# A change to a kernel

A Trainium2 kernel in raw Bass. Each change is traced through the code before it is run; then its result is given, and at the end why.

## The inputs

From the reference program:

~~~python
D_MODEL = 1024
BATCH = 1
SEQ = 256
DEPTH = 2
HEAD_DIM = 64
N_HEADS = 4
BRANCH_WIDTH = N_HEADS * HEAD_DIM
N_BRANCHES = 4
Q_BLOCK = 128
RMS_EPS = 1e-6
DSW_PATTERNS = ((128, 1), (512, 4), (2048, 16))
MLA_Q_RANK = 192
MLA_KV_RANK = 128
MLA_NOPE_DIM = 64
MLA_ROPE_DIM = 32
MLA_V_DIM = 64
ROPE_THETA = 10000.0
NSA_CMP_BLOCK = 32
NSA_CMP_STRIDE = 16
NSA_CMP_HIDDEN = 128
NSA_SEL_BLOCK = 64
NSA_TOP_N = 16
NSA_WINDOW = 512
NSA_KV_DIM = 64
NSA_FORCE_SCORE = 1e9
N_ALIBI_HEADS = 8
D_IN = sum(w for _, w in IN_SPLITS)
N_MIXERS = 2
N_ATTN_LAYERS = (DEPTH + 1) // 2
N_RWKV_LAYERS = DEPTH // 2
DA_HEADS = 8
DA_HEAD_DIM = D_MODEL // (2 * DA_HEADS)
DA_QBLOCK = 128
RMS_EPS_2 = 1e-5
RW_HEAD = 64
RW_HEADS = D_MODEL // RW_HEAD
RW_DECAY_LORA = max(32, int(round(1.8 * D_MODEL ** 0.5 / 32)) * 32)
RW_AAA_LORA = max(32, int(round(1.8 * D_MODEL ** 0.5 / 32)) * 32)
RW_MV_LORA = max(32, int(round(1.3 * D_MODEL ** 0.5 / 32)) * 32)
RW_GN_EPS = 64e-5
MOE_GROUPS = 4
def setup_inputs(seed=0):
    out = dict(first_inputs(seed))
    for name, value in second_inputs(seed + 1).items():
        if name != "x":
            out[name + "_2"] = value
    return out
def setup_inputs(seed=0):
    import zlib
    import numpy as np
    out = dict(_drawn_inputs(seed))
    spreads = {}
    factors = {'mla_q_norm': 7.563,
     'mla_kv_norm': 4.418,
     'nsa_b1': 8.0,
     'nsa_b2': 6.786,
     'b_merge': 8.0,
     'attn_subln_g_2': 6.259,
     'rw_w1_2': 8.0,
     'rw_w2_2': 8.0,
     'rw_a0_2': 5.66,
     'rw_k_k_2': 8.0,
     'rw_k_a_2': 7.034,
     'rw_lnx_g_2': 22.492,
     'rw_lnx_b_2': 24.318,
     'moe_rg_b_2': 8.0,
     'moe_re_b_2': 8.0}
    for name, (base, spread) in spreads.items():
        noise = np.random.default_rng([zlib.crc32(name.encode()), seed]).standard_normal(out[name].shape)
        drawn = base * np.exp(spread * noise) if base else spread * noise
        out[name] = __import__('jax').numpy.asarray(drawn.astype(out[name].dtype))
    for name, factor in factors.items():
        out[name] = (out[name] * factor).astype(out[name].dtype)
    return out
~~~

## The kernel

This version passes the check below. Parts that the changes do not touch are left out, as marked.

~~~python
import math
from contextlib import ExitStack
import numpy as np
import concourse.bass as bass
from concourse import mybir
F = mybir.dt.float32
ALU = mybir.AluOpType
ACT = mybir.ActivationFunctionType
AX = mybir.AxisListType.X
ADD, SUB, MUL, MAX, MIN = ALU.add, ALU.subtract, ALU.mult, ALU.max, ALU.min
P = 128
S = 256
D = 1024
NT = 2
KT = 8
L1 = 2
RING = 4
MORE = 4
SPARE = 1
# ... lines 20 to 22 left out
OWN = 5400
NEG = -1e30
E = 32
# ... lines 26 to 39 left out
        for tt in range(NT):
# ... lines 41 to 43 left out
    per_tile("bc", np.stack([np.where(dist >= 0, -sl_c[h] * dist, NEG) for h in HORD]))
# ... lines 45 to 50 left out
    for tt in range(NT):
# ... lines 52 to 97 left out
    def name(self, name):
        assert not self.known or self.at[name] == self.n, (name, self.at[name], self.n)
        self.at[name] = self.n
# ... lines 101 to 110 left out
    engine = None
# ... lines 112 to 120 left out
class Slots:
# ... lines 122 to 125 left out
        self.next, self.free, self.held, self.late = 0, [()] * len(self.tiles), set(), set()
# ... lines 127 to 134 left out
        old, self.free[i] = self.free[i], free
        self.of[name] = i
        return self.tiles[i], old
    def last(self, name):
# ... lines 139 to 152 left out
def bc(ap, shape):
    return ap.to_broadcast(shape)
def flat(a):
    return a.rearrange("p k s -> p (k s)")
def two(p, w):
    return p.rearrange("p (a n) -> p a n", a=2)[:, :, 0:w]
def u3(a):
    return a.rearrange("p (u n) -> p u n", n=64)
def at_(u):
    return u % 2 * 8 + u // 2
def blk_of(a, c, u):
    return a[64 * c:64 * c + 64, u * 64:(u + 1) * 64]
# ... lines 165 to 173 left out
def memory(nc, T, out, ctx):
# ... lines 175 to 181 left out
    m.dve, m.act, m.pool, m.pe = Done(sem("dve_done")), Done(sem("act_done")), Done(sem("pool_done")), Done(sem("pe_done"))
    m.engines = (m.dve, m.act, m.pool, m.pe)
    m.ps = Slots([ctx.enter_context(nc.psum_tensor(f"ps{i}", [P, 1024], F))[:, :] for i in range(4)])
# ... lines 185 to 195 left out
    m.hb = sb("hb", 2 * D).rearrange("p (t d) -> p t d", t=NT)
    m.hT = sb("hT", 2 * D).rearrange("p (k s) -> p k s", k=KT)
    m.mT = sb("mT", 2 * D).rearrange("p (k s) -> p k s", k=KT)
    m.small, m.small_at, m.small_next = sb("small", 256), {}, 0
    arena = m.arena = sb("arena", 21868)
# ... lines 201 to 206 left out
    tab = m.tab = {}
# ... lines 208 to 211 left out
        tab[k] = m.tcom[:, o:o + tabs[k].shape[1]]
# ... lines 213 to 235 left out
        tab[k] = carve(tabs[k].shape[1])
# ... lines 237 to 247 left out
    f.qT, f.kT = (carve(512).rearrange("p (j s) -> p j s", j=2) for _ in range(2))
# ... lines 249 to 263 left out
    f.rT, f.ksd, f.kwd = carve(256), carve(256), carve(256)
# ... lines 265 to 275 left out
    at[0] = OWN
    d.qT, d.kT = (carve(2048).rearrange("p (h s) -> p h s", h=8) for _ in range(2))
    d.v = carve(2048).rearrange("p (t n) -> p t n", t=NT)
    d.Sb, d.Pb, d.PTb = ([carve(512), carve(1024)] for _ in range(3))
    d.S2, d.P2 = ([carve(512), carve(1024)] for _ in range(2))
    at[0] = 0
    e = m.moe = Memory()
    e.acc = m.mT.rearrange("p k s -> p (k s)").rearrange("p (t d) -> p t d", t=NT)
# ... lines 284 to 293 left out
    e.hid = [m.hb[:, a, :] for a in range(2)]
    e.x2 = m.hb[:, 0, :]
    e.gu2, e.yb2 = [tab["cz0"], tab["cz1"][:, 0:512]], [m.hb[:, 1, 0:512], tab["cz1"][:, 512:1024]]
    own = [m.hb[:, 1, 512 + 256 * i:768 + 256 * i] for i in range(2)] + [carve(256), tab["cz1"][:, 0:256]]
    e.hs2, e.sg2 = ([b.rearrange("p (k a n) -> p k a n", k=4, a=2) for b in own[i::2]] for i in range(2))
# ... lines 299 to 302 left out
    assert at[0] <= OWN
    at[0] = OWN
# ... lines 305 to 315 left out
    r.Lc = big()
# ... lines 317 to 322 left out
    assert at[0] <= OWN
    at[0] = OWN
    r.kT = big()
    r.own = [arena[:, at[0] + 1024 * i:at[0] + 1024 * i + 1024] for i in range(2)]
    r.xx = big()
    r.rT, r.kk, r.aT = (big() for _ in range(3))
    r.vt = carve(2048).rearrange("p (t n) -> p t n", t=NT)
    r.own += [arena[:, at[0] + 1024 * i:at[0] + 1024 * i + 1024] for i in range(4)]
# ... lines 331 to 336 stand in the diff
    return m
def tensor_program(t, m):
    pe, act, dve, pool = m.pe, m.act, m.dve, m.pool
    tab, idn, hT, x = m.tab, m.idn, m.hT, m.x
    ps = m.ps
    ps.restart()
    def mm(lst, name=None):
        for n, (o, l, r, first, last) in enumerate(lst):
            i = t.matmul(o, l, r, start=first, stop=last, skip_group_check=True)
            if n == len(lst) - 1:
                i.then_inc(*pe.one(name))
    def mm_on(lst):
        for o, l, r, first, last in lst:
            t.matmul(o, l, r, start=first, stop=last, skip_group_check=True)
    def mm_to(lst, count, name):
        for n, (o, l, r, first, last) in enumerate(lst):
            i = t.matmul(o, l, r, start=first, stop=last, skip_group_check=True)
            if n == len(lst) - 1:
                i.then_inc(*pe.to(count, name))
    def tr(lst, name=None):
        for n, (o, a, e) in enumerate(lst):
# ... lines 358 to 360 left out
    def tile(name, *free):
        p, old = ps.take(name, *free)
        for engine, done in old:
            t.wait_ge(*engine(done))
        return p
    def proj_T(w, rhs, nk, outs):
        return [(o, w[:, k, c], rhs[:, k, :], k == 0, k == nk - 1) for o, c in outs for k in range(nk)]
    def proj_tok(lhs, w, nk, o, c):
        return [(o[i], lhs[:, k, i * P:(i + 1) * P], w[:, k, c], k == 0, k == nk - 1) for i in range(NT) for k in range(nk)]
    def tile_T(name, src, i):
        p = tile(name, (act, name + " out a"), (dve, name + " out b"))
        tr([(p[:, k * P:(k + 1) * P], src[:, i, k * P:(k + 1) * P], idn) for k in range(KT)], name)
    def head(p, h):
        return p[64 * (h % 2):64 * (h % 2) + 64, S * (h // 2):S * (h // 2) + S]
    def attn(T, score, vals, *ready):
# ... lines 376 to 388 left out
        def values():
            p = tile(f"{T} pv", (dve, f"{T} o"))
            for i in (1, 0):
                t.wait_ge(*act(f"{T} pt{i}"))
            mm([(head(p, h)[:, s * P:S], vals(h, s), m.PT[s][:, HORD.index(h), :], s == 0, s == 1)
                for k in range(2) for s in range(2) for h in (2 * k, 2 * k + 1)], f"{T} pv")
        return scores, turned, values
# ... lines 396 to 400 left out
    def first_layer(l):
        f, L = m.first, f"l{l} "
        qT, kT, v, gates = f.qT, f.kT, f.v, []
# ... lines 404 to 501 left out
        scores, turned, values = attn(L + "a", score_qk(qT, lambda hh, j: kT[64 * hh:64 * hh + 64, j]), place(v),
# ... lines 503 to 548 left out
        scores, turned, values = attn(L + "s", score_qk(f.qTc, lambda hh, j: f.ksd[64 * hh:64 * hh + 64, :]), lambda h, s: f.vs[:, s, :],
# ... lines 550 to 583 left out
        scores, turned, values = attn(L + "w", score_qk(f.qTc, lambda hh, j: f.kwd[64 * hh:64 * hh + 64, :]), lambda h, s: f.vw[:, s, :],
# ... lines 585 to 594 left out
        for s in range(2):
            w = S - s * P
            p = tile(L + f"d z{s}", (dve, L + f"d z{s}"))
            t.wait_ge(*act(L + "d kT"))
# ... lines 599 to 654 left out
        for half in halves:
# ... lines 656 to 674 left out
    def diff_attention():
# ... lines 676 to 690 left out
        def proj_v(half, i, ks=range(KT)):
# ... lines 692 to 711 left out
        def values(g, i):
            n = f"da{g}{i} "
            p = tile(n + "pv", (act, n + "o"))
            t.wait_ge(*act(n + "pt"))
            t.wait_ge(*act(f"da v{g // 2}"))
            lst = []
            for hl in range(2):
                for s in range(i + 1):
                    c, h = hl * (i + 1) + s, 2 * g + hl
                    lst.append((p[:, hl * P:(hl + 1) * P], d.PTb[i][:, c * P:(c + 1) * P], d.v[:, s, h * P:(h + 1) * P], s == 0, s == i))
            mm(lst, n + "pv")
# ... lines 723 to 728 left out
        def out(i, half, halves=range(2)):
            product("da", d.oT, i, range(4 * half, 4 * half + 4), act(f"da oT{i}{half} out a"), dve(f"da oT{i}{half} out b"), halves=halves)
# ... lines 731 to 781 left out
    def moe(l):
# ... lines 783 to 832 left out
        def several(pr, before, R):
# ... lines 834 to 861 left out
            dst = (psum[0][:, 512:1024], psum[1][:, 0:512], psum[1][:, 512:1024])
# ... lines 863 to 1022 left out
        ps.free = [((dve, M + "experts"), (act, M + "experts"))] * 2 + [((dve, M + "end"), (act, M + "experts"))] * 2
# ... lines 1024 to 1030 left out
    def rwkv():
        r = m.rw
        B = blocks(m)
# ... lines 1034 to 1040 left out
        def proj(name, ready, src, halves=range(2)):
# ... lines 1042 to 1062 left out
        mm([o for k in range(KT) for o in ((p[0:64, 0:256], lv[:, k, 0:64], r.xb[:, k, :], k == 0, k == 7),
                                           (p[64:128, 512:768], lv[:, k, 64:128], r.xc[:, k, :], k == 0, k == 7))], "rw wa")
        for half in range(2):
# ... lines 1066 to 1073 left out
        sq3 = flat(r.gt).rearrange("p (k s) -> p k s", k=KT)
# ... lines 1075 to 1099 left out
        t.wait_ge(*dve("rw rk"))
        mm([(p[32 * (k % 4):32 * (k % 4) + 32, 512 * (k // 4):512 * (k // 4) + 256], tab["hnd32"], r.xa[:, k, :], True, True)
            for k in range(KT)], "rw bon")
        def values(half):
            n = f"rw v{half}"
            p = tile(n, (act, n))
            o3 = p.rearrange("p (t n) -> p t n", t=NT)
            t.wait_ge(*m.w.landed(n))
            t.wait_ge(*dve("rw mix2"))
            mm(proj_tok(r.xc, wcols(m.w(n), KT, 512), KT, [o3[:, i, :] for i in range(NT)], slice(0, 512)), n)
        def pair(i, n, lhs, rhs):
            name = f"rw{i} {n}"
            p = tile(name, (dve, name + " out"))
# ... lines 1113 to 1129 stand in the diff
            mm([(blk_of(p, c, u), blk_of(B[i]["Y"], c, u), tab["i64"][64 * c:64 * c + 64, :], True, True) for u in range(16) for c in range(2)], name)
        def tokens(i, n, src):
            name = f"rw{i} {n}"
            p = tile(name, (act, name))
            tr([(p[:, k * P:(k + 1) * P], src[:, k, i * P:(i + 1) * P], idn) for k in range(KT)], name)
# ... lines 1135 to 1174 stand in the diff
        for i in range(NT):
# ... lines 1176 to 1235 stand in the diff
        def oT(i, half):
            name = f"rw oT{i}{half}"
            p = tile(name, (act, name + " out"))
# ... lines 1239 to 1250 stand in the diff
        seen(1, (0, 1))
        for i in range(NT):
            for half in range(2):
                oT(i, half)
                product("rw", r.oT, i, range(4 * half, 4 * half + 4), act(f"rw oT{i}{half} out"))
        join("rw", 1, range(NT))
    t.wait_ge(*pool("zeros"))
    mm([(ps.tiles[3][:, 0:256], m.mT[:, 0, 0:P], m.mT[:, 1, :], True, True) for _ in range(13)], "warm")
# ... lines 1259 to 1262 left out
    rare0 = moe(0)
    rwkv()
    rare1 = moe(1)
    rare0()
    rare1()
def blocks(m):
# ... lines 1269 to 1282 stand in the diff
    pe, act, dve, pool = m.pe, m.act, m.dve, m.pool
    tab, x, ps, sml, vcol, rrow = m.tab, m.x, m.ps, m.sml, m.vcol, m.rrow
    def after_own():
        if dve.n:
            v.wait_ge(*dve.all())
    def tt(o, a, b, op, name=None):
        after_own()
        v.tensor_tensor(o, a, b, op).then_inc(*dve.one(name))
    def ts(o, a, s1, s2, op0, op1, name=None):
        after_own()
        if op1 is None:
            v.tensor_scalar(o, a, s1, None, op0).then_inc(*dve.one(name))
        else:
            v.tensor_scalar(o, a, s1, s2, op0, op1).then_inc(*dve.one(name))
# ... lines 1297 to 1305 left out
    def cp(o, a, name=None):
        after_own()
        v.tensor_copy(o, a).then_inc(*dve.one(name))
# ... lines 1309 to 1311 left out
    def spread(n, a, name):
        st, mv = sml(f"{n} st", 12), sml(f"{n} mv", 2)
        for half in range(2):
# ... lines 1315 to 1317 left out
        v.bn_aggr(mv, st).then_inc(*dve.one())
        ts(mv[:, 1:2], mv[:, 1:2], 1e-5, None, ADD, None, name)
        return mv
    def norm_in(l, i):
# ... lines 1322 to 1328 left out
        v.wait_ge(*act(n + " sq"))
        ts(ss, ss, 1.0 / D, 1e-6, MUL, ADD, n + " ms")
        v.wait_ge(*act(n + " rms"))
        rec(ss, ss)
        ts(m.hb[:, i, :], x[:, i, :], ss, None, MUL, None, n + " scaled")
# ... lines 1334 to 1336 left out
        for k in range(4, KT):
            ts(m.hT[:, k, i * P:(i + 1) * P], p[:, k * P:(k + 1) * P], vcol("norm_g", 8 * l + k), None, MUL, None,
               n + " out b" if k == KT - 1 else None)
    def scores(n, T, p, Sb, SL, scale, bias, guard):
        s_ = Sb[:, 0:4 * SL]
        v.wait_ge(*pe(T + " score" + n))
        stt(s_.rearrange("p (a n) -> p a n", a=2), two(p, 2 * SL), scale, bias.rearrange("p (a n) -> p a n", a=2), MUL, ADD,
# ... lines 1344 to 1360 left out
    def attn(T, was, scale, bias, into):
# ... lines 1362 to 1366 left out
        def summed(gated=None):
            for i in (1, 0):
                normed(str(i), T, P * (i + 1), False, gated and gated(i))
# ... lines 1370 to 1373 left out
    def first_layer(l):
# ... lines 1375 to 1428 left out
        scored, summed, outputs = attn(L + "a", None if l == 0 else "l0 w", 0.125, lambda i: tab[f"ba{i}"], gated_into(0))
# ... lines 1430 to 1434 left out
        v.wait_ge(*act(L + "b sq"))
# ... lines 1436 to 1468 left out
        v.wait_ge(*pe(L + "b rT"))
# ... lines 1470 to 1489 left out
        scored, summed, outputs = attn(L + "s", L + "b", 0.125, lambda i: tab[f"bc{i}"], copied)
# ... lines 1491 to 1529 left out
        scored, summed, outputs = attn(L + "w", L + "n", 0.125, lambda i: tab[f"bc{i}"], added)
# ... lines 1531 to 1572 left out
    def final_norm(i):
# ... lines 1574 to 1577 left out
        v.wait_ge(*act(n + " sq"))
# ... lines 1579 to 1585 left out
    def layer_norm(n, product, rows, i, name):
        st, mv = sml(f"{n} st", 12), sml(f"{n} mv", 2)
# ... lines 1588 to 1593 left out
        def normed():
            after_own()
            v.bn_aggr(mv, st).then_inc(*dve.one())
# ... lines 1597 to 1622 left out
    def diff_attention():
# ... lines 1624 to 1648 left out
        def heads(i, half, a):
            return a[:, i, 512 * half:512 * half + 512].rearrange("p (h n) -> p h n", h=4)
# ... lines 1651 to 1729 left out
    def moe(l):
# ... lines 1731 to 1781 left out
        def several(pr, before, R):
# ... lines 1783 to 1797 left out
            src = (psum[0][:, 512:1024], psum[1][:, 0:512], psum[1][:, 512:1024])
# ... lines 1799 to 1878 left out
        mv = spread(f"{M} 1", acc[:, 1, :], f"{M} var1")
# ... lines 1880 to 1889 left out
        for half in range(2):
# ... lines 1891 to 1895 left out
    def rwkv():
        r = m.rw
        hT, xx, kT, kk, aT, Lc, lw, rT = m.hT, r.xx, r.kT, r.kk, r.aT, r.Lc, r.lw, r.rT
        B = blocks(m)
        def mix(i, dst):
            for k in range(KT):
                if i == 1:
                    if k in (0, 2, 4):
                        v.wait_ge(*act(("rw in0a out", "rw in0 out", "rw in1 out")[k // 2]))
                        ks = slice(k, 8 if k == 4 else k + 2)
                        ts(xx[:, ks, 0:1], hT[:, ks, 0:1], -1.0, None, MUL, None)
                    tt(xx[:, k, 1:S], hT[:, k, 0:S - 1], hT[:, k, 1:S], SUB)
                stt(dst[:, k, :], xx[:, k, :], vcol("mu", 8 * i + k), hT[:, k, :], MUL, ADD, f"rw mix1 {k}" if i == 1 else None)
# ... lines 1909 to 1914 left out
        g_, v_ = flat(r.gt), flat(r.vt)
# ... lines 1916 to 1920 left out
        tt(g_, flat(kk), flat(kk), MUL, "rw kk2")
# ... lines 1922 to 1925 left out
        tt(flat(kT), v_, flat(kT), MUL)
        for k in range(KT):
            after_own()
            v.tensor_tensor_scan(Lc[:, k, :], tab["rst"], lw[:, k, :], 0.0, MUL, ADD).then_inc(*dve.one())
        tt(flat(lw), flat(Lc), flat(lw), SUB, "rw decay")
# ... lines 1931 to 1941 left out
        for k in range(KT):
            stt(r.xa[:, k, :], rT[:, k, :], vcol("rk", k), kT[:, k, :], MUL, MUL, "rw rk" if k == KT - 1 else None)
        v.wait_ge(*act("rw e1"))
        tt(flat(rT), flat(rT), v_, MUL)
        cp(r.pc, ka3.rearrange("p k (c s) -> p k c s", c=4)[:, :, :, 63], "rw pc")
        tt(flat(aT), flat(aT), flat(kk), MUL)
        v.wait_ge(*act("rw e3"))
        tt(flat(kT), flat(kT), flat(r.xb), MUL)
        tt(flat(aT), flat(aT), flat(r.xb), MUL)
        v.wait_ge(*act("rw e2"))
        stt(flat(kk), flat(kk), -1.0, flat(lw), MUL, MUL, "rw kk out")
        v.wait_ge(*pe("rw bon"))
# ... lines 1954 to 2001 stand in the diff
                return bc(a.unsqueeze(2), [P, 8, 64])
            if 0 in parts:
                red(mu, h8, ADD)
                ts(mu, mu, 1.0 / 64, None, MUL, None)
                tt(h8, h8, wide(mu), SUB)
            if 1 not in parts:
                return
            tt(sq, y, y, MUL)
# ... lines 2010 to 2015 left out
            tt(y, y, r.gt[:, i, cols], MUL)
            tt(y, y, r.add[i][:, cols], ADD, n + " normed")
        def decayed(c, src):
            tt(r.S[c + 1].rearrange("p (k n) -> p k n", k=KT), src.rearrange("p (k n) -> p k n", k=KT),
               bc(r.pc[:, :, c:c + 1], [P, KT, 64]), MUL, f"rw S{c + 1}")
        def state(c):
            v.wait_ge(*act(f"rw{c // 2} G"))
            v.wait_ge(*pe(f"rw scan{c}"))
            s_ = r.S[c + 1]
# ... lines 2025 to 2033 stand in the diff
            v.wait_ge(*act(f"rw{i} y0"))
            tt(y4, y4, ps(f"rw{i} y1")[rows].rearrange("p (a k n) -> p a k n", a=2, k=KT), ADD, f"rw{i} y1")
        to_state(0)
        v.wait_ge(*act("rw0 G"))
        decayed(0, B[0]["G"][:, 0:512])
        reads(0)
# ... lines 2040 to 2043 left out
        reads(1)
# ... lines 2045 to 2048 left out
        for half in range(2):
# ... lines 2050 to 2057 left out
def scalar_program(s, m):
    pe, act, dve = m.pe, m.act, m.dve
    T, tab, x, ps, sml, vcol = m.T, m.tab, m.x, m.ps, m.sml, m.vcol
# ... lines 2061 to 2063 left out
    def fn(o, a, f, name=None, bias=None, scale=1.0, acc=None):
        after_own()
        k = {"scale": scale}
        if bias is not None:
            k["bias"] = bias
        if acc is not None:
            k["accum_out"] = acc
        s.activation(o, a, f, **k).then_inc(*act.one(name))
    def cp(o, a, name=None):
        after_own()
        s.activation(o, a, ACT.Copy).then_inc(*act.one(name))
    def norm_in(l, i):
# ... lines 2076 to 2081 left out
        fn(m.hb[:, i, :], x[:, i, :], ACT.Square, n + " sq", acc=ss)
# ... lines 2083 to 2087 left out
        for k in range(4):
            fn(m.hT[:, k, i * P:(i + 1) * P], p[:, k * P:(k + 1) * P], ACT.Copy, n + " out a" if k == 3 else None,
               scale=vcol("norm_g", 8 * l + k))
# ... lines 2091 to 2099 left out
    def first_layer(l):
# ... lines 2101 to 2131 left out
        def turned(T):
            for i in (1, 0):
                s.wait_ge(*pe(f"{T} tr{i}"))
                p4 = ps(f"{T} tr{i}")[:, 0:512 * (i + 1)].rearrange("p (u s n) -> p u s n", u=4, s=i + 1)
                for k in range(i + 1):
                    dst = m.PT[k] if k else m.PT[0][:, :, i * P:(i + 1) * P]
# ... lines 2138 to 2165 left out
        for half in range(2):
# ... lines 2167 to 2213 left out
    def layer_norm(n):
        mv = sml(f"{n} mv", 2)
# ... lines 2216 to 2228 left out
    def diff_attention():
# ... lines 2230 to 2255 left out
        def values(g, i):
            n = f"da{g}{i} "
            s.wait_ge(*pe(n + "pv"))
            cp(d.o[:, i, 2 * g * P:(2 * g + 2) * P], ps(n + "pv")[:, 0:256], n + "o")
# ... lines 2260 to 2308 left out
    def moe(l):
# ... lines 2310 to 2320 left out
        def last(o, a, count, name):
            after_own()
            s.activation(o, a, ACT.Copy).then_inc(*act.to(count, name))
        def several(pr, before, R):
# ... lines 2325 to 2335 left out
            src = (psum[0][:, 512:1024], psum[1][:, 0:512], psum[1][:, 512:1024])
# ... lines 2337 to 2394 left out
        ss, mv, y = sml(f"{M} ss0", 2), sml(f"{M} 1 mv", 2), e.acc[:, 0, :]
# ... lines 2396 to 2408 left out
    def rwkv():
        r = m.rw
        B = blocks(m)
        for half in range(2):
            p4 = ps(f"rw in{half}").rearrange("p (k s) -> p k s", k=4)
            for a in range(2):
                n = f"rw in{half}" + ("a", "")[a]
                s.wait_ge(*pe(n))
                cp(m.hT[:, 4 * half + 2 * a:4 * half + 2 * a + 2, :], p4[:, 2 * a:2 * a + 2, :], n + " out")
        def proj_out(name, dst):
            for half in range(2):
                n = f"rw {name}{half}"
                s.wait_ge(*pe(n))
                cp(dst[:, 4 * half:4 * half + 4, :], ps(n).rearrange("p (k s) -> p k s", k=4), n)
        proj_out("k", r.kT)
# ... lines 2424 to 2428 left out
        for half in range(2):
            for n_, dst, bias in (("lw", r.lw, "w0"), ("aT", r.aT, "a0")):
                n = f"rw {n_}{half}"
                s.wait_ge(*pe(n))
                for c in range(4):
                    fn(dst[:, 4 * half + c, :], ps(n)[:, c * 256:(c + 1) * 256], ACT.Sigmoid, n if c == 3 else None,
                       bias=vcol(bias, 4 * half + c))
        for k in range(KT):
            fn(r.kk[:, k, :], r.kT[:, k, :], ACT.Copy, "rw kk" if k == KT - 1 else None, scale=vcol("kk", k))
        proj_out("r", r.rT)
# ... lines 2439 to 2448 left out
        fn(flat(r.vt), flat(r.Lc), ACT.Exp, "rw e1", scale=dec)
        fn(flat(r.xb), flat(r.Lc), ACT.Exp, "rw e3", scale=-dec)
        fn(flat(r.lw), flat(r.lw), ACT.Exp, "rw e2", scale=dec)
# ... lines 2452 to 2455 left out
        for half in range(2):
            n = f"rw v{half}"
            s.wait_ge(*pe(n))
            cp(r.vt[:, :, 512 * half:512 * half + 512], ps(n).rearrange("p (t n) -> p t n", t=NT), n)
        def out(i, n, dst, mark=" out"):
            s.wait_ge(*pe(f"rw{i} {n}"))
            cp(dst, ps(f"rw{i} {n}"), f"rw{i} {n}{mark}")
        for i in range(NT):
            s.wait_ge(*pe(f"rw{i} sq d"))
# ... lines 2465 to 2486 stand in the diff
            cp(B[i]["G"][:, 0:w], ps(f"rw{i} G")[:, 0:w], f"rw{i} G")
            if i:
                fn(r.mu[1][0:1, 0:1], tab["one"][0:1, 0:1], ACT.Sqrt)
            out(i, "y0", m.hb[:, i, :], "")
        s.wait_ge(*m.pool("rw o1 ready"))
        rows(2)
# ... lines 2493 to 2500 left out
        for i, half in ((0, 0), (0, 1), (1, 0), (1, 1)):
# ... lines 2502 to 2507 left out
    fn(sml("tiny", 1)[0:1], m.mT[0:1, 0, 0:1], ACT.Sqrt)
# ... lines 2509 to 2514 left out
    for done, i, c in (("ln0", 0, slice(0, D)), ("ln1a", 1, slice(0, 512)), ("ln1", 1, slice(512, D))):
# ... lines 2516 to 2518 left out
def gpsimd_program(g, m):
    pe, act, dve, pool = m.pe, m.act, m.dve, m.pool
    def both(o, a, b, op, name=None):
        g.wait_ge(*pool.all())
        g.tensor_tensor(o, a, b, op).then_inc(*pool.one(name))
    g.memset(m.mT[:, 0:2, :], 0.0).then_inc(*pool.one("zeros"))
    g.wait_ge(m.consts_landed, 32)
    for l in range(L1):
        L = f"l{l} "
        (b11, b12), (b21, b22) = [[m.hT[:, 4 * k:4 * k + 4, P * i:P * i + P] for i in range(NT)] for k in range(2)]
# ... lines 2529 to 2553 left out
    for l in range(2):
# ... lines 2555 to 2560 left out
        if l == 0:
            for i in range(NT):
# ... lines 2563 to 2565 left out
                g.tensor_tensor(u3(d["Y"]), u3(d["n"]), bc(m.tab["i64"].unsqueeze(1), [P, 16, 64]), ADD).then_inc(*pool.one(f"rw{i} Y"))
# ... lines 2567 to 2570 left out
            g.wait_ge(*pe("rw1 ktok"))
# ... lines 2572 to 2578 left out
def sync_program(y, m):
    T, pe, act, dve = m.T, m.pe, m.act, m.dve
    ring, count, free = list(m.ring) + m.moe.lent + m.extra, [0] * (RING + MORE + SPARE), [None] * (RING + MORE + SPARE)
    order = list(range(RING))
    def slot(name, freed):
# ... lines 2584 to 2588 left out
        free[k] = ((pe, freed),)
# ... lines 2590 to 2592 left out
    def cols(name, ap, c0, w, freed, kt=KT):
# ... lines 2594 to 2597 left out
    def pieces(name, freed, *parts):
        k = slot(name, freed)
        for dst, src in parts:
            count[k] += 1
            y.dma_start(dst(ring[k]), src).then_inc(m.w.sems[k], 16)
        landing(k, name)
    def first_tables():
        n = 0
        for dst, src in ((m.row, T["rows"]), (m.tfirst, T["tfirst"]), (m.tab["cz0"], T["cz0"]), (m.tab["cz1"], T["cz1"]),
                         (m.rw36, T["wr"])):
            y.dma_start(dst, src).then_inc(m.first_landed, 16)
# ... lines 2609 to 2612 left out
    for l in range(L1):
# ... lines 2614 to 2630 left out
        cols(L + "in2", win, 1024, 352, L + "b c")
        cols(L + "in0", win, 0, 512, L + "a qk")
# ... lines 2633 to 2635 left out
        cols(L + "in3", win, 1376, 512, L + "c q")
        merge_gate()
        cols(L + "in4", win, 1888, 396, L + "c v")
# ... lines 2639 to 2642 left out
        cols(L + "in5", win, 2284, 512, L + "c gate")
        cols(L + "in6", win, 2796, 512, L + "d v")
        cols(L + "in7", win, 3308, 256, L + "d gate")
# ... lines 2646 to 2652 left out
        for half in range(2):
            cols(L + f"wout{half}", T["w_out"][l], 512 * half, 512, L + "out1")
    wq = T["attn_w_qkv_2"][0]
    for name, c0 in (("v0", 2048), ("q0", 0), ("k0", 1024), ("q1", 512), ("k1", 1536), ("v1", 2560)):
        cols("da " + name, wq, c0, 512, "da " + name)
    for half in range(2):
        cols(f"da wo{half}", T["attn_w_o_2"][0], 512 * half, 512, "da out0")
    def experts(l, ready, late=()):
        if l == 0:
            free[RING + MORE] = ((pe, "l1 gate15 p3"),)
        M = f"moe{l} "
        for k in range(MORE):
            free[RING + k] = ready[k]
        order[2:2] = [RING + k for k in range(MORE) if k not in late]
        order.extend(RING + k for k in late)
        order[0:0] = [RING + MORE + k for k in range(SPARE)]
        for pr in range(E // 2):
            N = M + f"{pr} "
            for q in range(4):
                cols(N + f"gu{q}", T["moe_w_gu_2"][l, pr], 2 * D * q, 2 * D, N + f"gu{q}", 2)
            for q in range(2):
                cols(N + f"dn{q}", T["moe_w_down_2"][l, pr], 2 * D * q, 2 * D, N + f"dn{q}", 2)
        order[:] = [k for k in order if k < RING]
# ... lines 2676 to 2678 left out
    for half in range(2):
        cols(f"rw k{half}", wr[1], 512 * half, 512, f"rw k{half}")
    cols("rw lora1", T["lora1"], 0, 288, "rw g")
    pieces("rw lora2", "rw gt1", (lambda s: s[:, 0:1024], T["lora2"]), (lambda s: s[:, 1024:2048], T["rw_g2_2"][0, 0:128]),
           *[((lambda j: lambda s: s[32 * j:32 * j + 32, 2048:3072])(j), T["rw_g2_2"][0, 128:160]) for j in range(4)])
    for half in range(2):
        cols(f"rw r{half}", wr[0], 512 * half, 512, f"rw r{half}")
    for half in range(2):
        cols(f"rw v{half}", wr[2], 512 * half, 512, f"rw v{half}")
    m.spare = [order.pop(0) for _ in range(2)]
    for k in m.spare:
        free[k] = ((pe, "rw bulk"),)
        order.append(k)
# ... lines 2692 to 2698 stand in the diff
    landing(k, "rw wo1")
    over = ((pe, "rw1 y1"), (dve, "rw S3"), (act, "rw1 y0"), (m.pool, "rw o1 ready"))
    end = ((pe, "rw end"), (act, "rw end"), (dve, "rw end"))
    experts(1, (end, over, over, over), (0,))
def program(nc, T, out):
# ... lines 2704 to 2730 left out
_VECS = (("norm_g", 16), ("qn", 4), ("kvn", 2), ("nb1", 4), ("nb2", 2), ("bm", 64), ("mu", 48), ("w0", 8), ("a0", 8),
         ("kk", 8), ("ka", 8), ("rk", 8), ("subln", 1))
# ... lines 2733 to 2746 left out
def packed(a, widths):
    lead, (k, n) = a.shape[:-2], a.shape[-2:]
# ... lines 2749 to 2755 left out
def layout(i):
# ... lines 2757 to 2788 left out
    order = np.concatenate([np.arange(1888, 2080), np.arange(2144, 2208), np.arange(2080, 2144), np.arange(2208, 2284)])
# ... lines 2790 to 2814 left out
~~~

## The check

Each version is built for the chip and then run in the instruction-level simulator with its race detector on. The run must end, and the outputs must be finite and agree with the reference within bounds. A version can fail by a data race, a semaphore race, a deadlock, NaN or inf, wrong values, a read of memory that it has not written, or a refusal by the build. The simulator fills memory that was never written with NaN and refuses most reads of bytes that still belong to an earlier tile.

## Change 1, to the kernel above

~~~diff
--- before.py
+++ after.py
@@ -331,6 +331,8 @@
     r.xa, r.lw = (big() for _ in range(2))
     r.xb, r.xc = m.mT, m.hb.rearrange("p t d -> p (t d)").rearrange("p (k s) -> p k s", k=KT)
     r.bT, r.aa = r.aT, r.kk
+    r.ra = arena[:, OWN + 4096:OWN + 8192].rearrange("p (t k s) -> p t k s", t=2, k=KT)
+    r.rb_btok = [arena[:, o:o + 2048].rearrange("p (t x) -> p t x", t=2) for o in (OWN + 2048, OWN + 13312)]
     r.add = [flat(r.kT)[:, 1024 * i:1024 * i + 1024] for i in range(NT)]
     r.oT = r.Lc
     r.S = [None, r.st.rearrange("p k n -> p (k n)"), tab["cz1"][:, 0:512], tab["cz1"][:, 512:1024]]
@@ -1113,17 +1115,32 @@
             mm([(blk_of(p, c, 8 * a + k), lhs[64 * a:64 * a + 64, k, i * P + 64 * c:i * P + 64 * c + 64],
                  rhs[64 * a:64 * a + 64, k, i * P + 64 * c:i * P + 64 * c + 64], True, True)
                 for k in range(KT) for c in range(2) for a in range(2)], name)
-        def quads(i, n, lhs, rhs, out, order=None):
+        def with_both(i, n, lhs):
             name = f"rw{i} {n}"
-            p = tile(name, (out, name + " out"))
-            lat, rat, oat = order or (lambda u: u,) * 3
-            mm([(blk_of(p, c, oat(u)), blk_of(lhs, c, lat(u)), blk_of(rhs, c, rat(u)), True, True)
+            p = [tile(f"{name}{a}", (dve, f"{name}{a} out")) for a in range(2)]
+            mm([(p[a][64 * c:64 * c + 64, P * k:P * k + P], lhs[64 * a:64 * a + 64, k, i * P + 64 * c:i * P + 64 * c + 64],
+                 r.ra[64 * a:64 * a + 64, :, k, i * P + 64 * c:i * P + 64 * c + 64], True, True)
+                for k in range(KT) for c in range(2) for a in range(2)], name)
+        def quads(i, n, lhs, rhs, *free):
+            name = f"rw{i} {n}"
+            p = tile(name, *free)
+            mm([(blk_of(p, c, u), blk_of(lhs, c, u), blk_of(rhs, c, u), True, True) for u in range(16) for c in range(2)], name)
+        def step(n, rhs, last, power=None):
+            for i in range(NT):
+                name = f"rw{i} {n}"
+                t.wait_ge(*dve(f"rw{i} {last} out"))
+                if power:
+                    t.wait_ge(*act(f"rw{i} {power} out"))
+                    t.wait_ge(*dve(f"rw{i} {power} other"))
+                p = tile(name, (dve, name + " out"))
+                mm([(p[:, 64 * b:64 * b + 64], B[i]["P"][:, P * b:P * b + P], B[i][rhs][:, 64 * b:64 * b + 64], True, True)
+                    for b in range(16)], name)
+        def values_of_keys(i):
+            name = f"rw{i} mv"
+            p = tile(name, (act, name + " out"))
+            t.wait_ge(*dve(f"rw{i} ak"))
+            mm([(blk_of(p, c, u), blk_of(B[i]["ak"], c, at_(u)), blk_of(r.vt[:, i, :], c, u), True, True)
                 for u in range(16) for c in range(2)], name)
-        def summed(left, n, step):
-            for i in range(NT):
-                if step > 1:
-                    t.wait_ge(*dve(f"rw{i} {n}{step - 1} out"))
-                quads(i, f"{n}{step}", B[i][left], B[i]["X" if step > 1 else "Y"], dve)
         def turned(i, n):
             name = f"rw{i} {n}"
             p = tile(name, (act, name + " out"))
@@ -1135,40 +1152,32 @@
         values(0)
         t.wait_ge(*dve("rw kk out"))
         for i in range(NT):
-            pair(i, "N", r.bT, r.aa)
+            with_both(i, "N", r.bT)
             pair(i, "D", r.aa, r.bT)
-        values(1)
+            if i == 0:
+                values(1)
         p = tile("rw bonT", (dve, "rw bonT"))
         t.wait_ge(*dve("rw bon"))
         tr([(p[:, (2 * i + f) * P:(2 * i + f + 1) * P], r.xx[:, 4 + f, i * P:(i + 1) * P], idn) for i in range(NT) for f in range(2)], "rw bonT")
         for i in range(NT):
             t.wait_ge(*dve(f"rw{i} D out"))
-            quads(i, "sq n", B[i]["d"], B[i]["n"], act)
-            quads(i, "sq d", B[i]["n"], B[i]["d"], act)
-        for i in range(NT):
-            pair(i, "ak", r.kT, r.aa)
+            quads(i, "sq n", B[i]["d"], B[i]["n"], (act, f"rw{i} sq n out"))
+            quads(i, "sq d", B[i]["n"], B[i]["d"], (act, f"rw{i} sq d out"))
+        with_both(0, "K", r.kT)
         for i in range(NT):
             t.wait_ge(*act(f"rw{i} sq d out"))
             t.wait_ge(*pool(f"rw{i} Y"))
-            quads(i, "inv1", B[i]["d"], B[i]["Y"], dve)
-            quads(i, "pw1", B[i]["n"], B[i]["d"], act)
+            quads(i, "inv1", B[i]["d"], B[i]["Y"], (dve, f"rw{i} inv1 out"))
+            quads(i, "pw1", B[i]["n"], B[i]["d"], (act, f"rw{i} pw1 out"), (dve, f"rw{i} pw1 other"))
         t.wait_ge(*act("rw v1"))
-        for i in range(NT):
-            t.wait_ge(*dve(f"rw{i} ak out"))
-            quads(i, "mv", B[i]["ak"], r.vt[:, i, :], act, (at_, lambda u: u, lambda u: u))
-        for i in range(NT):
-            t.wait_ge(*act(f"rw{i} pw1 out"))
-            t.wait_ge(*dve(f"rw{i} inv1 out"))
-        summed("d", "R", 1)
-        for i in range(NT):
-            pair(i, "rb", r.bT, r.rT)
-        summed("d", "R", 2)
-        for i in range(NT):
-            pair(i, "rk", r.kT, r.rT)
-        summed("d", "R", 3)
-        for i in range(NT):
-            t.wait_ge(*act(f"rw{i} mv out"))
-            tokens(i, "ktok", r.kT)
+        values_of_keys(0)
+        step("R1", "Y", "inv1", "pw1")
+        with_both(1, "K", r.kT)
+        step("R2", "X", "R1")
+        values_of_keys(1)
+        step("R3", "X", "R2")
+        t.wait_ge(*act("rw0 mv out"))
+        tokens(0, "ktok", r.kT)
         for i in range(NT):
             t.wait_ge(*dve(f"rw{i} R3 out"))
             turned(i, "X0")
@@ -1176,60 +1185,58 @@
             tokens(i, "atok", r.aa)
         for i in range(NT):
             t.wait_ge(*act(f"rw{i} X0 out"))
-            quads(i, "Q", B[i]["Dm"], B[i]["X"], act)
-        for i in range(NT):
-            t.wait_ge(*act(f"rw{i} Q out"))
-        summed("n", "P", 1)
-        for i in range(NT):
-            tokens(i, "btok", r.bT)
-        summed("n", "P", 2)
-        summed("n", "P", 3)
+            quads(i, "Q", B[i]["Dm"], B[i]["X"], (act, f"rw{i} Q out"), (dve, f"rw{i} Q other"))
+        t.wait_ge(*act("rw1 mv out"))
+        tokens(1, "ktok", r.kT)
+        step("P1", "Y", "R3", "Q")
+        tokens(0, "btok", r.bT)
+        step("P2", "X", "P1")
+        tokens(1, "btok", r.bT)
+        step("P3", "X", "P2")
         for i in range(NT):
             t.wait_ge(*dve(f"rw{i} P3 out"))
-            t.wait_ge(*act(f"rw{i} btok"))
-            quads(i, "U", B[i]["Y"], B[i]["mv"], act, (at_, lambda u: u, lambda u: u))
-            name = f"rw{i} W"
-            p = tile(name, (dve, name))
-            mm([(blk_of(p, c, u), blk_of(B[i]["Y"], c, at_(u)), blk_of(B[i]["atok"], c, u), True, True)
-                for u in range(16) for c in range(2)], name)
+            t.wait_ge(*act(f"rw{i} atok"))
+            for j in range(2):
+                name = f"rw{i} UW{j}"
+                p = tile(name, (act, f"rw{i} UW{j} a"), (dve, f"rw{i} UW{j} b"))
+                mm([(p[64 * c:64 * c + 64, P * (u % 8):P * (u % 8) + P], blk_of(B[i]["Y"], c, at_(u)),
+                     B[i]["mv atok"][64 * c:64 * c + 64, u], True, True) for u in range(8 * j, 8 * j + 8) for c in range(2)], name)
         def onto(u, c):
             return slice(64 * (u % 2), 64 * (u % 2) + 64), slice(512 * c + 64 * (u // 2), 512 * c + 64 * (u // 2) + 64)
         def gained(i):
             d = B[i]
             uc = [(u, c) for u in range(16) for c in range(2 - i)]
-            name = f"rw{i} H"
-            p = tile(name, (dve, name))
-            t.wait_ge(*dve(name[:-1] + "W"))
-            mm([(p[onto(u, c)], blk_of(d["W"], c, u), blk_of(d["btok"], c, u), True, True) for u, c in uc], name)
+            p = [tile(f"rw{i} RH{c}", (dve, f"rw{i} R{c}")) for c in range(2)]
+            t.wait_ge(*dve(f"rw{i} UW1 b"))
+            t.wait_ge(*act(f"rw{i} UW1 a"))
+            t.wait_ge(*act(f"rw{i} btok"))
+            for n, c in ((c + 1, c) for c in range(2)):
+                w = 64 if i and c else P
+                mm([(p[c][64 * (u % 2):64 * (u % 2) + 64, P * (u // 2):P * (u // 2) + w], blk_of(d["W"], c, u),
+                     d["rb btok"][64 * c:64 * c + 64, 0:w // 64, 64 * u:64 * u + 64], True, True) for u in range(16)], f"rw{i} RH{c}")
             name = f"rw{i} G"
             p = tile(name, (act, name))
-            t.wait_ge(*act(f"rw{i} U out"))
             mm([(p[onto(u, c)], blk_of(d["ktok"], c, u), blk_of(r.vt[:, i, :], c, u), u < 2, False) for u, c in uc])
             mm([(p[onto(u, c)], blk_of(d["btok"], c, u), blk_of(d["U"], c, u), False, True) for u, c in uc], name)
-        def reads(i):
-            name = f"rw{i} R"
-            p = tile(name, (dve, name))
-            mm([(p[onto(u, c)], blk_of(B[i]["W"], c, u), blk_of(B[i]["rb"], c, at_(u)), True, True)
-                for u in range(16) for c in range(2)], name)
         def chunk_own(i):
             name, d = f"rw{i} y0", B[i]
             p = tile(name, (act, name))
             mm([(blk_of(p, c, u), blk_of(d["rk"], c, at_(u)), blk_of(r.vt[:, i, :], c, u), u % 8 == 0, False)
                 for u in range(16) for c in range(2)])
-            mm([(blk_of(p, c, u), blk_of(d["rb"], c, at_(u)), blk_of(d["U"], c, u), False, True)
+            mm([(blk_of(p, c, u), blk_of(d["rb"], c, u), blk_of(d["U"], c, u), False, True)
                 for u in range(16) for c in range(2)], name)
         def scan(c):
             name = f"rw scan{c}"
             p = tile(name, (dve, f"rw S{c + 1}"))
             t.wait_ge(*dve(f"rw S{c}"))
-            t.wait_ge(*dve(f"rw{c // 2} H"))
+            t.wait_ge(*dve(f"rw{c // 2} H{c % 2}"))
             h = B[c // 2]["H"][:, 512 * (c % 2):512 * (c % 2) + 512]
             mm([(blk_of(p, a, k), blk_of(h, a, k), blk_of(r.S[c], a, k), True, True) for k in range(KT) for a in range(2)], name)
         def seen(i, chunks):
             name = f"rw{i} y1"
             p = tile(name, (dve, name))
-            t.wait_ge(*dve(f"rw{i} R"))
             for c in chunks:
+                t.wait_ge(*dve(f"rw{i} R{c}"))
                 t.wait_ge(*dve(f"rw S{2 * i + c}"))
             mm([(blk_of(p, c, 8 * a + k), r.rT[64 * a:64 * a + 64, k, i * P + 64 * c:i * P + 64 * c + 64],
                  blk_of(r.S[2 * i + c], a, k), True, True) for k in range(KT) for c in chunks for a in range(2)], name)
@@ -1239,12 +1246,10 @@
             t.wait_ge(*dve(f"rw o{i}{half} normed"))
             tr([(p[:, k * P:(k + 1) * P], m.hb[:, i, (4 * half + k) * P:(4 * half + k + 1) * P], idn) for k in range(4)], name)
         gained(0)
-        reads(0)
         chunk_own(0)
         seen(0, (1,))
         gained(1)
         scan(1)
-        reads(1)
         scan(2)
         chunk_own(1)
         pe.name("rw bulk")
@@ -1269,14 +1274,16 @@
     r, B = m.rw, []
     for i in range(NT):
         slot = m.ring[m.spare[i]]
-        d = {"P": slot[:, 0:2048], "rb": slot[:, 2048:3072], "rk": slot[:, 3072:4096], "Q": flat(m.mT if i else r.Lc),
-             "Nm": flat(m.hT)[:, 1024 * i:1024 * i + 1024], "Dm": r.own[3 * i], "E": r.own[3 * i + 1], "ak": r.own[3 * i + 2],
-             "mv": m.hb[:, i, :]}
-        for pair, names in (("P", "nY"), ("Q", "dX")):
+        d = {"P": slot[:, 0:2048], "Dm": slot[:, 2048:3072], "rk": slot[:, 3072:4096], "Q": flat(m.mT if i else r.Lc),
+             "rb": r.own[3 * i], "btok": r.own[3 * i + 1], "ak": r.own[3 * i + 2], "rb btok": r.rb_btok[i],
+             "mv atok": (flat(m.hT) if i else m.hb.rearrange("p t d -> p (t d)")).rearrange("p (u t n) -> p u t n", u=16, t=2)}
+        for pair, names in (("P", "nd"), ("Q", "YX")):
             for k in range(2):
                 d[names[k]] = d[pair][:, 1024 * k:1024 * k + 1024]
-        d["U"], d["W"], d["H"], d["G"] = d["n"], d["d"], d["E"], d["X"]
-        d["atok"], d["btok"], d["ktok"] = d["Nm"], d["Dm"], d["ak"]
+        d["UW"] = d["P"].rearrange("p (t u n) -> p t u n", t=2, u=16)
+        d["full"] = d["P"].rearrange("p (b c n) -> p b c n", b=16, c=2)
+        d["U"], d["W"], d["H"], d["G"] = d["n"], d["d"], d["Dm"], d["X"]
+        d["ktok"] = d["ak"]
         B.append(d)
     return B
 def vector_program(v, m):
@@ -1954,48 +1961,71 @@
         cp(xx[:, 4:6, :], two(ps("rw bon"), 256), "rw bon")
         def mask(k):
             return bc(tab[k].unsqueeze(1), [P, 16, 64])
-        def masked(i, n, *outs):
-            v.wait_ge(*pe(f"rw{i} {n}"))
-            for dst, key in outs:
-                tt(u3(B[i][dst]), u3(ps(f"rw{i} {n}")), mask(key), MUL, f"rw{i} {dst}")
-            dve.name(f"rw{i} {n} out")
+        def half_of(i, n, a, t_):
+            return ps(f"rw{i} {n}{a}").rearrange("p (k t n) -> p t k n", k=KT, t=2)[:, t_]
+        def masked(dst, src, key, name=None):
+            tt(dst, src, bc(tab[key].unsqueeze(1), [P, dst.shape[1], 64]), MUL, name)
+        def heads(dst, a):
+            return u3(dst)[:, 8 * a:8 * a + 8]
+        def inverse_starts(i):
+            d = B[i]
+            rb = d["rb"].rearrange("p (k a n) -> p a k n", k=KT, a=2)
+            v.wait_ge(*pe(f"rw{i} N"))
+            for a in range(2):
+                masked(heads(d["n"], a), half_of(i, "N", a, 1), "m16", f"rw{i} n" if a else None)
+            v.wait_ge(*pe(f"rw{i} D"))
+            masked(u3(d["d"]), u3(ps(f"rw{i} D")), "n16", f"rw{i} D out")
+            for a in range(2):
+                masked(heads(d["Dm"], a), half_of(i, "N", a, 1), "mof")
+                masked(rb[:, a], half_of(i, "N", a, 0), "mle", f"rw{i} N{a} out")
+        def keys_read(i):
+            d = B[i]
+            v.wait_ge(*pe(f"rw{i} K"))
+            for a in range(2):
+                masked(heads(d["ak"], a), half_of(i, "K", a, 1), "mlt", f"rw{i} ak" if a else None)
+                masked(heads(d["rk"], a), half_of(i, "K", a, 0), "mle", f"rw{i} K{a} out")
         def add(i, n, dst):
             v.wait_ge(*pe(f"rw{i} {n}"))
             tt(B[i][dst], B[i]["Y"], ps(f"rw{i} {n}"), ADD, f"rw{i} {n} out")
-        def summed(n, step):
+        def other_half(i, n):
+            v.wait_ge(*pe(f"rw{i} {n}"))
+            tt(B[i]["full"][:, 8:16], bc(u3(ps(f"rw{i} {n}"))[:, 8:16].unsqueeze(2), [P, 8, 2, 64]),
+               bc(tab["hnd"].unsqueeze(1).unsqueeze(3), [P, 8, 2, 64]), MUL, f"rw{i} {n} other")
+        def step(n, dst):
             for i in range(NT):
-                add(i, f"{n}{step}", "X" if step < 3 else "Y")
-        for i in range(NT):
-            masked(i, "N", ("n", "m16"), ("Dm", "mof"))
-            masked(i, "D", ("d", "n16"))
+                add(i, n, dst)
+        for i in range(NT):
+            inverse_starts(i)
         v.wait_ge(*pe("rw bonT"))
         cp(r.bon.rearrange("p t (f q c) -> p (t f) q c", f=2, q=4),
            ps("rw bonT")[:, 0:512].rearrange("p (g q n) -> p g q n", g=4, q=4)[:, :, :, 0:2], "rw bonT")
-        for i in range(NT):
-            masked(i, "ak", ("ak", "mlt"))
+        keys_read(0)
         for i in range(NT):
             v.wait_ge(*pool(f"rw{i} Y"))
             add(i, "inv1", "Y")
-        summed("R", 1)
-        for i in range(NT):
-            masked(i, "rb", ("rb", "mle"))
-        summed("R", 2)
-        for i in range(NT):
-            masked(i, "rk", ("rk", "mle"))
-        summed("R", 3)
-        for i in range(NT):
-            v.wait_ge(*pe(f"rw{i} Q"))
-        for step in (1, 2, 3):
-            summed("P", step)
-        for i in range(NT):
-            v.wait_ge(*pe(f"rw{i} W"))
-            cp(B[i]["W"], ps(f"rw{i} W"), f"rw{i} W")
+            other_half(i, "pw1")
+        step("R1", "X")
+        keys_read(1)
+        step("R2", "X")
+        step("R3", "Y")
+        for i in range(NT):
+            other_half(i, "Q")
+        step("P1", "X")
+        step("P2", "X")
+        step("P3", "Y")
+        for i in range(NT):
+            for j in range(2):
+                v.wait_ge(*pe(f"rw{i} UW{j}"))
+                cp(B[i]["UW"][:, :, 8 * j + 4:8 * j + 8], ps(f"rw{i} UW{j}").rearrange("p (u t n) -> p t u n", u=8, t=2)[:, :, 4:8], f"rw{i} UW{j} b")
+        def read_or_gained(i, c, t_):
+            return ps(f"rw{i} RH{c}").rearrange("p (k t n) -> p t k n", k=KT, t=2)[:, t_]
         def to_state(i):
-            v.wait_ge(*pe(f"rw{i} H"))
-            tt(u3(B[i]["H"]), u3(ps(f"rw{i} H")), mask("i64"), ADD, f"rw{i} H")
+            for c in range(2 - i):
+                v.wait_ge(*pe(f"rw{i} RH{c}"))
+                tt(u3(B[i]["H"])[:, 8 * c:8 * c + 8], read_or_gained(i, c, 1), bc(tab["i64"].unsqueeze(1), [P, KT, 64]), ADD, f"rw{i} H{c}")
         def norm(i, half, parts=(0, 1)):
             cols, heads = slice(512 * half, 512 * half + 512), slice(8 * half, 8 * half + 8)
-            y, sq, n = m.hb[:, i, cols], B[0]["Dm"][:, cols], f"rw o{i}{half}"
+            y, sq, n = m.hb[:, i, cols], B[0]["btok"][:, cols], f"rw o{i}{half}"
             h8, s8 = (a.rearrange("p (h n) -> p h n", h=8) for a in (y, sq))
             mu, va = r.mu[i][:, heads], r.va[i][:, heads]
             def wide(a):
@@ -2025,9 +2055,10 @@
             tt(s_, ps(f"rw scan{c}")[:, 0:512], B[c // 2]["G"][:, 512 * (c % 2):512 * (c % 2) + 512], ADD)
             decayed(c, s_)
         def reads(i):
-            v.wait_ge(*pe(f"rw{i} R"))
-            rt = rT[:, :, i * P:(i + 1) * P].rearrange("p k (c n) -> p c k n", c=2)
-            tt(rt, rt, ps(f"rw{i} R").rearrange("p (c k n) -> p c k n", c=2, k=KT), ADD, f"rw{i} R")
+            for c in range(2):
+                v.wait_ge(*pe(f"rw{i} RH{c}"))
+                rt = rT[:, :, i * P + 64 * c:i * P + 64 * c + 64]
+                tt(rt, rt, read_or_gained(i, c, 0), ADD, f"rw{i} R{c}")
         def seen(i, rows):
             y4 = m.hb[rows, i, :].rearrange("p (k a n) -> p a k n", k=KT, a=2)
             v.wait_ge(*pe(f"rw{i} y1"))
@@ -2465,22 +2496,30 @@
             s.wait_ge(*m.pool(f"rw{i} Y"))
             out(i, "sq n", B[i]["n"])
             out(i, "sq d", B[i]["d"])
-        for i in range(NT):
-            out(i, "pw1", B[i]["d"])
-        for i in range(NT):
-            out(i, "mv", B[i]["mv"])
-        for i in range(NT):
-            out(i, "ktok", B[i]["ktok"], "")
+        def first_half(i, n):
+            s.wait_ge(*pe(f"rw{i} {n}"))
+            for c in range(2):
+                fn(B[i]["full"][:, 0:8, c], u3(ps(f"rw{i} {n}"))[:, 0:8], ACT.Copy, f"rw{i} {n} out" if c else None, scale=m.tab["hnd"][:, c:c + 1])
+        for i in range(NT):
+            first_half(i, "pw1")
+        for i in range(NT):
+            s.wait_ge(*pe(f"rw{i} mv"))
+            cp(B[i]["mv atok"][:, :, 0], u3(ps(f"rw{i} mv")), f"rw{i} mv out")
+        out(0, "ktok", B[0]["ktok"], "")
         for i in range(NT):
             out(i, "X0", B[i]["X"])
         for i in range(NT):
-            out(i, "atok", B[i]["atok"], "")
-        for i in range(NT):
-            out(i, "Q", B[i]["n"])
+            s.wait_ge(*pe(f"rw{i} atok"))
+            cp(B[i]["mv atok"][:, :, 1], u3(ps(f"rw{i} atok")), f"rw{i} atok")
+        for i in range(NT):
+            first_half(i, "Q")
+        out(1, "ktok", B[1]["ktok"], "")
         for i in range(NT):
             out(i, "btok", B[i]["btok"], "")
         for i in range(NT):
-            out(i, "U", B[i]["U"])
+            for j in range(2):
+                s.wait_ge(*pe(f"rw{i} UW{j}"))
+                cp(B[i]["UW"][:, :, 8 * j:8 * j + 4], ps(f"rw{i} UW{j}").rearrange("p (u t n) -> p t u n", u=8, t=2)[:, :, 0:4], f"rw{i} UW{j} a")
         for i in range(NT):
             s.wait_ge(*pe(f"rw{i} G"))
             w = 1024 >> i
@@ -2692,7 +2731,7 @@
     y.wait_ge(*pe("rw1 D"))
     cols("rw wo0", T["rw_w_o_2"][0], 0, 512, "rw out1")
     k = slot("rw wo1", "rw out1")
-    for q, step in enumerate(("rw1 ak", "rw1 mv", "rw1 rb", "rw1 rk")):
+    for q, step in enumerate(("rw0 K", "rw0 mv", "rw1 K", "rw1 mv")):
         y.wait_ge(*pe(step))
         count[k] += 1
         y.dma_start(ring[k][:, 1024 * q:1024 * q + 1024], T["rw_w_o_2"][0][:, 4096 + 1024 * q:5120 + 1024 * q]).then_inc(m.w.sems[k], 16)
~~~

### Trace

**Step 1. Hunks in order.**
- memory: adds view `r.ra` (OWN+4096..8192) and `r.rb_btok` (OWN+2048..4096 and OWN+13312..15360).
- tensor helpers: `with_both` uses two PSUM tiles per call; `quads` takes its frees; `step` multiplies by 128-wide blocks; `values_of_keys` replaces the mv quads.
- tensor order: N/D, K, R, Q, P, UW, RH reordered; `reads` is merged into `gained`.
- `blocks`: P="nd", Q="YX", Dm in the spare slot, rb/btok in own, mv and atok in hb (i=0) or hT (i=1), H=Dm.
- vector: masks per half, `other_half`, UW copies, per-chunk H and R; norm scratch becomes `btok`.
- scalar: `first_half`, mv/atok writes, ktok reordered, UW copies.
- sync: pacing names for wo1.

**Step 2. Do the new views name the right bytes?** `kT` takes OWN..2048. `r.own[0:2]` is formed without moving `at`, so it lies on `xx` (2048..4096). rT is 4096..6144, kk 6144..8192, aT 8192..10240, vt 10240..12288. own[2..5] start at 12288, over xa and lw. So `r.ra` has t=0 rT and t=1 kk, which is `aa`. `rb_btok[0]` is own[0], own[1]; 13312 is own[3], then own[4]. These match `"rb": r.own[3 * i], "btok": r.own[3 * i + 1]`.

**Step 3. Is anything live under them?** own[1] holds `xx[:, 4:6]` ("rw bon") until PE's bonT. ACT writes btok0 only after pe "rw0 btok", which is later in PE order. own[2], own[3] lie on xa, read by PE "rw bon", which DVE awaited. lw's last printed reader is DVE's `"rw kk out"`. ak/ktok stay in own[2], own[5]; each ktok transpose follows its own mv matmul.

hb is also `xc`. mv0 is produced after `t.wait_ge(*act("rw v1"))`, so both v projections have read it. mv1 goes to hT after dve "rw1 ak", which follows every DVE mix. y0 overwrites hb after PE passed both UW pairs.

**Step 4. Y moved to Q.** Pool now writes Y into Lc (i=0) or mT (i=1). Pool's own wait is in left-out lines; the name `rw{i} n` survives on the second n mask. By then DVE has waited for "rw e1" and "rw e3", the ACT readers of Lc and writer of xb. X remains the second half. ACT replaces n after `pool(f"rw{i} Y")` and pe "sq d".

**Step 5. Index orders.** N0/N1 hold (k,t,n); `half_of` takes t=1 for n, Dm, ak and t=0 for rb, rk, with the same masks as the removed pairs. n, ak, rk stay in 8a+k order. rb is written through `(k a n)`, block 2k+a, the natural order; `chunk_own` reads it at `u`, and RH at `64 * u`. UW columns are u, then t: t=0 is mv giving U=n, t=1 is atok giving W=d. RH puts u at P*(u//2), t=0 R, t=1 H, and the reader splits `(k t n)` likewise. For i=1, c=1 only 64 columns are written and only t=0 is read.

**Step 6. Is the block-diagonal product the old one?** `full[:, b, c]` is pw1's block times `hnd[:, c]`. ACT writes b 0..7, DVE b 8..15. If hnd marks partition halves, the 128-row lhsT gives both diagonal products. The definition of `tab["hnd"]` is left out. All of P is rewritten before R1, which waits for both writers, and before P1, which names "Q". Writing over n and d waits for pe pw1, after inv1 read d.

**Step 7. PSUM collisions.** pw1, Q: ACT reads columns 0..511, DVE 512..1023: two banks. UW splits u 0..3 and 4..7 the same way. The Trainium skill's PSUM page warns about two engines on one bank × quadrant, and about row tiles sharing a bank. `with_both` gives each `a` (row tile) its own tile; RH gives each `c` its own. UW keeps row c with partitions 64c, different quadrants. Each product is one starting matmul within one bank, so clearing bits loses no sum.

**Step 8. Operand rules.** `other_half` has one PSUM input and three free dims (8,2,64). ACT's scale is a [P,1] operand. Pool touches SBUF only. Matmul widths are at most 128.

**Step 9. Can the four tiles deadlock?** Taking slots in rotation: v0 s0, N0/N1/D of i=0 in s1..s3, v1 s0, i=1 in s1..s3. rw1 N0 waits for rw0 "N0 out"; DVE needs rw0 D for that, already issued. bonT s0, sq n0 s1, sq d0 s2, sq n1 s3, sq d1 s0, K0/K1(0) s1/s2, inv1(0) s3, pw1(0) s0, inv1(1) s1, pw1(1) s2, mv0 s3.

Middle: R1 s0/s1, K(1) s2/s3 awaiting pw1(1) and act "rw0 mv out"; ACT does pw1, pw1, mv0, so this moves. R2 s0/s1, mv1 s2, R3 s3/s0, ktok0 s1, X0 s2/s3, atok s0/s1, Q s2/s3, ktok1 s0, P1 s1/s2, btok0 s3, P2 s0/s1, btok1 s2, P3 s3/s0. ACT's order mv1, ktok0, X0, atok, Q, ktok1, btok equals PE's.

**Step 10. The tail.** UW s1,s2,s3,s0; RH(0) s1,s2; G0 s3; y0 s0; y1 s1; RH(1) s2,s3; G1 s0; scan1 s1, scan2 s2. DVE does `to_state(0)`, the G wait, `decayed(0...)`, `reads(0)`, so freeing RH on R covers H. scan1 now needs dve "rw0 y1", and scan2 needs "rw1 R0". A DVE that put `state(1)` before `seen(0)`, or `state(2)` before `reads(1)`, would hang. Those lines are left out. PE's order is seen(0), gained(1), scan(1), formerly reads(1), scan(2); the printed lines show no cycle.

**Step 11. Dropped waits and reuse.** G loses the "U out" wait but has "UW1 a" and "UW1 b" above it; ACT's ktok and btok precede that. H in the spare slot is read by scan(1), scan(2), before `pe.name("rw bulk")` frees it; rk and P likewise. The scratch `B[0]["btok"]` lies in the same first 4096 columns as the old own[0]. Pool rewrites kT after pe "rw1 ktok", still kT's last PE read. The wo1 names occur in PE order: rw0 K, rw0 mv, rw1 K, rw1 mv.

**Step 12. Weighing.** No fault follows from the printed lines. The riskiest new access is the block-diagonal overwrite of n and d, closed by pe pw1 / pe Q before it and `power` waits after it. The remaining risk is the hidden DVE order of Step 10 and the hnd table. The forecast is a pass.

Verdict before the run: it passes the check (chance of passing: 77 in 100).

### Result

The version passed the check. It also gave the right result on a Trainium2 chip.

## Why change 1 passed

A near version failed with a data race:

~~~text
PsumBankConflict: PSUM bank conflict (core 0): DVE READ(ps2) and the earlier Activation READ(ps2) both use PSUM bank 4, partitions 0-31, and nothing orders them: the earlier instruction is Activation instruction #477 and engine DVE is only synchronized with Activation instructions through #476.
Prior Instruction I-3676 : ACT Activation wait:S[act_done]>=644 out=[dt.float32@ring0_set:[[4096, 128], [128, 16], [1, 64]]] in=[dt.float32@ps2_set:[[1024, 128], [1, 1024]], 0, dt.float32@tcom_set+576:[[1414, 128], [1, 1]], 0] func=ActivationFunctionType.Copy  update:S[act_done]++1
[cut]
~~~

From that version to this one (the hunks that bear on the fault; 7 others are left out):

~~~diff
--- before.py
+++ after.py
@@ -1989,5 +1990,6 @@
         def other_half(i, n):
             v.wait_ge(*pe(f"rw{i} {n}"))
-            ts(B[i]["full"][:, :, 1], u3(ps(f"rw{i} {n}")), tab["hnd"][:, 1:2], None, MUL, None, f"rw{i} {n} other")
+            tt(B[i]["full"][:, 8:16], bc(u3(ps(f"rw{i} {n}"))[:, 8:16].unsqueeze(2), [P, 8, 2, 64]),
+               bc(tab["hnd"].unsqueeze(1).unsqueeze(3), [P, 8, 2, 64]), MUL, f"rw{i} {n} other")
         def step(n, dst):
             for i in range(NT):
@@ -2015,5 +2017,5 @@
             for j in range(2):
                 v.wait_ge(*pe(f"rw{i} UW{j}"))
-                cp(u3(B[i]["W"])[:, 8 * j:8 * j + 8], ps(f"rw{i} UW{j}").rearrange("p (u t n) -> p u t n", u=8, t=2)[:, :, 1], f"rw{i} W{j}")
+                cp(B[i]["UW"][:, :, 8 * j + 4:8 * j + 8], ps(f"rw{i} UW{j}").rearrange("p (u t n) -> p t u n", u=8, t=2)[:, :, 4:8], f"rw{i} UW{j} b")
         def read_or_gained(i, c, t_):
             return ps(f"rw{i} RH{c}").rearrange("p (k t n) -> p t k n", k=KT, t=2)[:, t_]
@@ -2497,5 +2499,6 @@
         def first_half(i, n):
             s.wait_ge(*pe(f"rw{i} {n}"))
-            fn(B[i]["full"][:, :, 0], u3(ps(f"rw{i} {n}")), ACT.Copy, f"rw{i} {n} out", scale=m.tab["hnd"][:, 0:1])
+            for c in range(2):
+                fn(B[i]["full"][:, 0:8, c], u3(ps(f"rw{i} {n}"))[:, 0:8], ACT.Copy, f"rw{i} {n} out" if c else None, scale=m.tab["hnd"][:, c:c + 1])
         for i in range(NT):
             first_half(i, "pw1")
@@ -2517,5 +2520,5 @@
             for j in range(2):
                 s.wait_ge(*pe(f"rw{i} UW{j}"))
-                cp(u3(B[i]["U"])[:, 8 * j:8 * j + 8], ps(f"rw{i} UW{j}").rearrange("p (u t n) -> p u t n", u=8, t=2)[:, :, 0], f"rw{i} U{j}")
+                cp(B[i]["UW"][:, :, 8 * j:8 * j + 4], ps(f"rw{i} UW{j}").rearrange("p (u t n) -> p t u n", u=8, t=2)[:, :, 0:4], f"rw{i} UW{j} a")
         for i in range(NT):
             s.wait_ge(*pe(f"rw{i} G"))
~~~

The easiest place to break was the two-engine evacuation of one product. Apart from waits on their own engine, `other_half` and `first_half` both wait only for the same `pe` mark, so nothing orders DVE against Activation there. The rule, stated by the message and by the Trainium skill's PSUM page, is that two engines may not touch one bank in the same quadrant unordered, reads included.

What keeps it right is the split by columns. Activation reads `u3(ps(f"rw{i} {n}"))[:, 0:8]`, 512 fp32, one 2 KiB bank. DVE reads `[:, 8:16]`, the other bank. Each engine writes both block columns, multiplied by both columns of `hnd`.

The near version split by destination column instead: `full[:, :, 0]` on Activation and `full[:, :, 1]` on DVE, each reading the whole tile. The message's Activation instruction I-3676 reads `[1, 1024]` of `ps2`, writes `[128, 16], [1, 64]` and takes a scale operand: that is the near `first_half`. Bank 4 is the first bank of `ps2`. The DVE instruction is cut, so that the DVE read of `ps2` is the near `other_half` is inferred from the code.

The near `UW` copies also shared both banks, taking t=0 and t=1 of every u. That they would fail too is not run. This version gives u 0..3 of each tile to Activation and 4..7 to DVE.

The trace in hindsight. Step 7 decided it: it put pw1, Q and UW reads of the two engines in separate banks, which recounts as 8 × 64 = 512 and 4 × 128 = 512 columns. Step 12 ranked the overwrite of n and d as riskiest, while the near run broke on the bank split of Step 7.

Step 9 rested on rotation in `take`, whose choice of slot is in left-out lines; Step 10 on the left-out DVE order; Step 6 on the contents of `hnd`; Step 4 on Pool's left-out wait. The pass shows no hang from the first two and right values with that table, and no race reported at Pool's write. The chip's right result agrees.

To carry over. When one matmul result in PSUM is evacuated by two engines at once, compute which 2 KiB bank each engine's columns fall in. Splitting by interleaved columns, or by destination columns with each engine reading the whole tile, leaves both engines in both banks, and reads against reads collide too.
